# A change to a kernel

A Trainium2 kernel in raw Bass. Each change is traced through the code before it is run; then its result is given, and at the end why.

## The inputs

From the reference program:

~~~python
D_MODEL = 1024
BATCH = 1
SEQ = 256
DEPTH = 2
HEAD_DIM = 64
N_Q_HEADS = 8
N_KV_HEADS = 2
GQA_GROUP = N_Q_HEADS // N_KV_HEADS
WINDOW = 128
ROPE_THETA = 10000.0
RET_HEADS = 4
RET_QK_DIM = 128
RET_V_DIM = 2 * RET_QK_DIM
RET_CHUNK = 128
RET_THETA = 10000.0
D_FF = 4 * D_MODEL
EPS = 1e-6
ATT_Q = N_Q_HEADS * HEAD_DIM
ATT_KV = N_KV_HEADS * HEAD_DIM
RET_QK = RET_HEADS * RET_QK_DIM
RET_V = RET_HEADS * RET_V_DIM
SPLIT_SIZES = (ATT_Q, ATT_KV, ATT_KV, RET_QK, RET_QK, RET_V, RET_V, D_MODEL, D_MODEL)
W_IN = sum(SPLIT_SIZES)
SPLIT_POINTS = tuple(int(v) for v in np.cumsum(SPLIT_SIZES)[:-1])
ATT_WIDTH = D_MODEL // 2
HEAD_DIM_2 = 128
ATT_HEADS = ATT_WIDTH // HEAD_DIM_2
ROT_DIM = HEAD_DIM_2 // 4
ROPE_THETA_2 = 500000.0
MOBA_BLOCK = 256
MOBA_TOPK = 3
Q_CHUNK = 128
POOL_WIDTH = D_MODEL // 2
POOL_WINDOWS = (2, 4, 8, 16)
POOL_GROUPS = len(POOL_WINDOWS)
POOL_GROUP_W = POOL_WIDTH // POOL_GROUPS
EVEN_IN = 4 * ATT_WIDTH + 2 * POOL_WIDTH
S5_STATE = 64
def setup_inputs(seed=0):
    out = dict(first_inputs(seed))
    for name, value in second_inputs(seed + 1).items():
        if name != "x":
            out[name + "_2"] = value
    return out
def setup_inputs(seed=0):
    import zlib
    import numpy as np
    out = dict(_drawn_inputs(seed))
    spreads = {}
    factors = {'o_lam_re_2': 8.0,
     'o_b_re_2': 2.979,
     'o_b_im_2': 3.315,
     'o_c_re_2': 2.919,
     'o_c_im_2': 3.127,
     'o_glu_b_2': 8.0,
     'o_ln_b_2': 8.0}
    for name, (base, spread) in spreads.items():
        noise = np.random.default_rng([zlib.crc32(name.encode()), seed]).standard_normal(out[name].shape)
        drawn = base * np.exp(spread * noise) if base else spread * noise
        out[name] = jnp.asarray(drawn.astype(out[name].dtype))
    for name, factor in factors.items():
        out[name] = (out[name] * factor).astype(out[name].dtype)
    return out
~~~

## The kernel

This version passes the check below. Parts that the changes do not touch are left out, as marked.

~~~python
from contextlib import ExitStack
import concourse.bass as bass
import numpy as np
from concourse import mybir
F32 = mybir.dt.float32
F32R = mybir.dt.float32r
ALU = mybir.AluOpType
ACT = mybir.ActivationFunctionType
AX_X = mybir.AxisListType.X
P = 128
D = 1024
SEQ = 256
DEPTH = 2
T = SEQ // P
KD = D // P
COLS = 512
KP = 4
EPS = 1e-6
FF = 4 * D
F_GROUPS = FF // COLS
HEAD = 64
Q_HEADS = 8
KV_HEADS = 2
PAIRS = Q_HEADS // 2
RET_HEADS = 4
# ... lines 26 to 43 left out
RQ, RK, AQ, AKV, RV0, RV1, RG0, RG1, GA0, GA1, GB0, GB1 = range(12)
W_IN_START = (768, 1280, 0, 512, 1792, 2304, 2816, 3328, 3840, 4352, 4864, 5376)
W_IN_GROUPS = len(W_IN_START)
AKV_WIDTH = 256
# ... lines 48 to 50 left out
PIECE_MLP = PIECE_O + 4
UP_PIECE = [PIECE_MLP] + [PIECE_MLP + 4 * f - 2 for f in range(1, F_GROUPS)]
DOWN_PIECE = [PIECE_MLP + 4 + 4 * f for f in range(F_GROUPS - 1)] + [PIECE_MLP + 4 * F_GROUPS - 2]
ARENA = 19968
PIECES = PIECE_MLP + 4 * F_GROUPS
# ... lines 56 to 59 left out
USES = USE_UP + F_GROUPS
E_PIECE = DEPTH * PIECES
E_OUT_PIECE = E_PIECE + 12
# ... lines 63 to 70 left out
GLU_USE = O_USE + 5
PW_USE = GLU_USE + 2
O_OUT_USE = PW_USE + 1
SU, CA, CB, GC, GD = range(5)
O_START = (0, 1024, 1536, 512, 2048)
# ... lines 76 to 81 stand in the diff
    0, 16, 32, 48, 64, 80, 84, 88, 96, 100, 104)
KEPT_TABLES = ("ident", "minus_half", "odd_group_row", "odd_group_state")
def shape_constants():
    f = np.float32
    part = np.arange(P)
    pos = np.arange(SEQ, dtype=f)
    tabs = {"ident": np.eye(P, dtype=f), "minus_half": np.full((P, 4), -0.5)}
    def by_tile(a):
        return np.concatenate([a[t * P:(t + 1) * P] for t in range(T)], axis=1)
    half = HEAD // 2
    ang = pos[:, None] * (f(10000.0) ** (-np.arange(half, dtype=f) / f(half)))[None]
# ... lines 93 to 104 left out
    before = np.where(part[None, :] > part[:, None], 0.0, NEG)
# ... lines 106 to 116 left out
    at, where = 0, {}
# ... lines 118 to 122 left out
def build_program(nc, ins, consts, where, out):
    ctx = ExitStack()
    with ctx:
        def sb(name, shape, dt=F32):
            return ctx.enter_context(nc.sbuf_tensor(name, shape, dt))
        def sem(name):
            return ctx.enter_context(nc.semaphore(name))
# ... lines 130 to 133 left out
        ident = tab("ident")
        FIRST_TABLES = where[KEPT_TABLES[-1]][1]
        conv_diag = const[:, FIRST_TABLES:FIRST_TABLES + 2 * CHUNK * P].rearrange("p (k c) -> p k c", c=P)
        raw = sb("raw", [P, RAW_RING, KP, COLS])
        w_hi = sb("w_hi", [P, SPLIT_RING, KP, COLS], F32R)
        w_lo = sb("w_lo", [P, SPLIT_RING, KP, COLS], F32R)
        x = sb("x_sb", [P, T, D])
        h = sb("h_sb", [P, T, D])
        hT_hi = sb("hT_hi", [P, KD, SEQ], F32R)
        hT_lo = sb("hT_lo", [P, KD, SEQ], F32R)
# ... lines 144 to 162 left out
        rstd = sb("rstd", [P, NORMS, T])
# ... lines 164 to 257 left out
        bank = ctx.enter_context(nc.psum_tensor("bank", [P, 8, 512], F32))
        OUT = [bank[:, 0, :], bank[:, 1, :]]
        TURN = [bank[:, i, :] for i in (3, 4, 6, 7)]
        ROWS_T = [bank[:, i, :] for i in (6, 7, 3, 4)]
        ACC = [[bank[:, 2, :], bank[:, 3, :]], [bank[:, 4, :], bank[:, 5, :]]]
# ... lines 263 to 273 left out
        raw_landed = [sem(f"raw_landed{i}") for i in range(RAW_RING)]
        hi_ready = sem("hi_ready")
        lo_ready = sem("lo_ready")
        lo_pool_ready = sem("lo_pool_ready")
        piece_used = sem("piece_used")
        out0_done = sem("out0_done")
        out_free = [sem(f"out_free{i}") for i in range(2)]
        dt_spread = sem("dt_spread")
        vec_turned = sem("vec_turned")
        vec_ready = sem("vec_ready")
        sq_done = [sem(f"sq_done{t}") for t in range(T)]
        mean_ready = sem("mean_ready")
# ... lines 286 to 291 stand in the diff
        rot_done = [sem(f"rot_done{t}") for t in range(T)]
        rope_done = [sem(f"rope_done{t}") for t in range(T)]
        ret_turned = sem("ret_turned")
        rqT_ready = sem("rqT_ready")
        rkT_ready = sem("rkT_ready")
# ... lines 297 to 358 left out
        post_ready = sem("post_ready")
# ... lines 360 to 378 left out
        x_final = sem("x_final")
        stored = sem("stored")
# ... lines 381 to 417 left out
        def piece_split(eng, p):
            if p in POOL_PIECES:
                eng.wait_ge(lo_pool_ready, POOL_PIECES.index(p) + 1)
            else:
                eng.wait_ge(lo_ready, p + 1 - sum(i < p for i in POOL_PIECES))
        def whole(eng, n, t):
            if t == 0:
                eng.wait_ge(out0_done, n + 1)
            else:
                eng.wait_ge(piece_used, last_piece(n) + 1)
        def rotate_pairs(eng, o, l, t, tmp):
            for g in (RQ, RK):
                eng.wait_ge(out_free[t], l * USES + g + 1)
            heads = 2 * RET_HEADS
# ... lines 432 to 444 left out
            eng.tensor_tensor(zp[:, :, :, 1], ap[:, :, :, 1], bp[:, :, :, 1], ALU.add).then_inc(rot_done[t], 1)
            eng.wait_ge(rot_done[t], l + 1)
        def rotate_halves(eng, o, l, t, tmp):
            for g in (AQ, AKV):
                eng.wait_ge(out_free[t], l * USES + g + 1)
            heads = Q_HEADS + KV_HEADS
            half = HEAD // 2
# ... lines 452 to 473 left out
        def _(sp):
            for t in range(T):
                sp.dma_start(x[:, t, :], ins["x"][0, t * P:(t + 1) * P, :]).then_inc(x_landed[t], 16)
            n = [0]
            def small_inputs():
                def vector_rows(at, v):
                    v = v.rearrange("(r c) -> r c", c=P)
                    sp.dma_start(rows[at:at + v.shape[0], :], v).then_inc(rows_landed, 16)
# ... lines 482 to 492 left out
                sp.dma_start(log_dt[:, :], ins["o_log_dt_2"].rearrange("a (s g) -> (a s) g", g=2)).then_inc(ldt_landed, 16)
                sp.dma_start(sink[:, :, :].rearrange("p l h -> p (l h)"),
                             ins["sinks"].rearrange("l h -> (l h)").partition_broadcast(P)).then_inc(sink_landed, 16)
            def load(piece):
                if n[0] == RAW_RING:
                    small_inputs()
                if n[0] == 2 * RAW_RING:
                    sp.dma_start(const[:, FIRST_TABLES:], consts[:, FIRST_TABLES:]).then_inc(const_landed, 16)
# ... lines 501 to 503 left out
                sp.dma_start(raw[:, slot, :, 0:piece.shape[2]], piece).then_inc(raw_landed[slot], 16)
                n[0] += 1
            for l in range(DEPTH):
# ... lines 507 to 515 left out
                for f in range(-2, F_GROUPS):
                    if l == DEPTH - 1 and f == 0:
                        for t in range(T):
                            sp.wait_ge(out_free[t], l * USES + USE_UP)
                        sp.dma_start(g_final, ins["g_final"].partition_broadcast(P)).then_inc(gfinal_landed, 16)
                        for b, w in enumerate(("o_b_re_2", "o_b_im_2")):
                            sp.dma_start(b_in[:, b, :, :], ins[w][0].rearrange("(s g) p i -> (g p) s i", g=2)).then_inc(s5_landed, 16)
                        for b, w in enumerate(("o_c_re_2", "o_c_im_2")):
                            sp.dma_start(c_in[:, b, :, :], ins[w][0].rearrange("(j g) o p -> (g o) j p", g=8)).then_inc(s5_landed, 16)
                    if f >= 0:
                        for c in range(2):
                            rows_f = ins["w_down"][l, f * COLS:(f + 1) * COLS, :]
                            load(square_piece(rows_f, c, 0))
                    if f + 2 < F_GROUPS:
                        for half in range(2):
                            load(square_piece(ins["w_up"][l], f + 2, half))
            for g in range(6):
                for half in range(2):
                    load(square_piece(ins["e_w_in_2"][0], (0, 1, 2, 4, 5, 3)[g], half))
                if g == 0:
                    sp.wait_ge(piece_used, E_PIECE)
                    sp.dma_start(pool_w[:, :, :], ins["e_pool_w_2"][0].rearrange("g c d -> c g d")).then_inc(poolw_landed, 16)
            for c in range(2):
                for half in (1, 0):
                    load(square_piece(ins["e_w_out_2"][0], c, half))
            sp.wait_ge(pv2_done, 2)
            sp.dma_start(g_post[0], ins["post_norm_g_2"][0].partition_broadcast(P)).then_inc(gpost_landed[0], 16)
            for g in range(5):
                for half in range(2):
                    load(square_piece(ins["o_w_in_2"][0], O_START[g] // COLS, half))
# ... lines 546 to 548 left out
            for c in range(2):
                for half in range(2):
                    load(square_piece(ins["o_w_out_2"][0], c, half))
                if c == 0:
                    sp.wait_ge(states_ready, HALF)
# ... lines 554 to 562 stand in the diff
                piece_split(pe, p)
            def out_ready(n, t):
                if n > 0:
                    pe.wait_ge(out_free[t], n)
            def products(parts, start, stop, shared=False, rows_hi=None, rows_lo=None):
                for i, (dst, a_hi, a_lo, b_hi, b_lo, rows_moving) in enumerate(parts):
                    first, last_one = start and i == 0, stop and i == len(parts) - 1
# ... lines 570 to 579 left out
                if rows_lo is not None:
                    for i, (dst, a_hi, a_lo, b_hi, b_lo, rows_moving) in enumerate(parts):
                        rows_lo(i)
                        last_one = stop and i == len(parts) - 1
                        if rows_moving:
                            mm = pe.matmul(dst, a_hi, b_lo, start=False, stop=last_one, skip_group_check=shared)
                        else:
                            mm = pe.matmul(dst, a_lo, b_hi, start=False, stop=last_one, skip_group_check=shared)
                return mm
            def rows_turned(turn, k0):
# ... lines 590 to 597 stand in the diff
                        pe.wait_ge(cat_lo, rows_ready[i])
                    s = p % SPLIT_RING
                    for t in range(T):
                        if i == 0:
                            out_ready(n, t)
                        at = slice(t * P, (t + 1) * P)
                        k0 = halves[i] * KP
                        parts = [(OUT[t][:, 0:width], in_hi[:, k0 + kk, at], in_lo[:, k0 + kk, at],
                                  w_hi[:, s, kk, 0:width], w_lo[:, s, kk, 0:width], False) for kk in range(KP)]
                        waits = rows_turned(turn, k0) if turn is not None and t == 0 else {}
                        last = products(parts, i == 0, i == pieces - 1, **waits)
                        if t == 0 and i == pieces - 1:
                            last.then_inc(out0_done, 1)
                    last.then_inc(piece_used, 1)
            def features_out(n, p0, pieces, in_hi, in_lo, turn=None, after=None):
                for i in range(pieces):
                    p = p0 + i
                    piece_ready(p)
                    s = p % SPLIT_RING
                    for j in range(HALF):
                        if i == 0 and j % 2 == 0:
                            out_ready(n, j // 2)
                        at = slice(j * P, (j + 1) * P)
                        dst = OUT[j // 2][:, (j % 2) * SEQ:(j % 2 + 1) * SEQ]
                        parts = [(dst, w_hi[:, s, kk, at], w_lo[:, s, kk, at], in_hi[:, i * KP + kk, :],
                                  in_lo[:, i * KP + kk, :], True) for kk in range(KP)]
                        waits = rows_turned(turn, i * KP) if turn is not None and j == 0 else {}
                        last = products(parts, i == 0 and j % 2 == 0, i == pieces - 1, shared=True, **waits)
                        if j == 1 and i == pieces - 1:
                            last.then_inc(out0_done, 1)
# ... lines 628 to 636 stand in the diff
                        for t in range(T):
                            if k % 2 == 0:
                                pe.wait_ge(ready(t), need(t, i))
# ... lines 640 to 647 stand in the diff
                pe.wait_ge(rows_landed, 16 * 10)
                pe.wait_ge(vec_ready, 1)
                pe.transpose(bank[:, 5, 0:V_ROWS], rows[0:V_ROWS, :], ident[0:V_ROWS, 0:V_ROWS]).then_inc(vec_turned, 1)
                pe.transpose(bank[:, 2, 0:CONV_K * HALF], conv_rows[0:CONV_K * HALF, :],
                             ident[0:CONV_K * HALF, 0:CONV_K * HALF]).then_inc(vec_turned, 1)
                pe.wait_ge(dt_spread, 1)
                pe.transpose(bank[:, 4, 0:S5_TILES], dt_rows[:, :, :].rearrange("s g p -> s (g p)"),
                             ident[0:S5_TILES, 0:S5_TILES]).then_inc(vec_turned, 1)
            def window(l, g):
                if l == 0 and g == 1:
                    turn_vectors()
                if g == 3:
# ... lines 660 to 663 left out
                    for i in range(4):
                        for j in (2 * i, 2 * i + 1):
                            for t in range(T):
                                c = (j % 2) * SEQ + t * P
                                last = pe.transpose(TURN[i][:, c:c + P], z_ret[:, t, j * P:(j + 1) * P], ident)
                        last.then_inc(ret_turned, 1)
                if g == 4:
# ... lines 671 to 673 left out
                    for b, src, n in ((2, z_att, 0), (5, z_att, 2), (3, ak_twice, 0)):
                        for j in range(2):
                            for t in range(T):
                                c = j * SEQ + t * P
                                last = pe.transpose(bank[:, b, c:c + P], src[:, t, (n + j) * P:(n + j + 1) * P], ident)
                        last.then_inc(att_turned, 1)
                if g == 5:
# ... lines 681 to 683 left out
                    for n in range(T):
                        at = slice(n * P, (n + 1) * P)
# ... lines 686 to 698 left out
                        if hd % 2:
                            last.then_inc(kv_done, 1)
                if 5 <= g < 5 + PAIRS:
                    i = g - 5
# ... lines 703 to 712 stand in the diff
                if 6 <= g < 6 + PAIRS:
                    n = l * PAIRS + g - 6
                    pe.wait_ge(probs_ready, n + 1)
                    if g > 6:
                        pe.wait_ge(probsT_even, n)
                        pe.wait_ge(probsT_odd, n)
                    for e in range(2):
                        for b in range(3):
                            last = pe.transpose(bank[:, (2, 5)[e], b * P:(b + 1) * P], probs[:, e, b * P:(b + 1) * P], ident)
                    last.then_inc(probs_turned, 1)
                if 7 <= g < 7 + PAIRS:
# ... lines 724 to 731 left out
                    for e in range(2):
                        kv = (2 * i + e) // (Q_HEADS // KV_HEADS)
                        v_at = slice(640 + kv * HEAD, 640 + (kv + 1) * HEAD)
                        dst = bank[e * HEAD:(e + 1) * HEAD, 3, :]
# ... lines 736 to 757 left out
            def mlp_up(l, f):
                features_out(l * USES + USE_UP + f, l * PIECES + UP_PIECE[f], 2, hT_hi, hT_lo,
                             turn=4 * l + 3 if f == 0 else None)
            def mlp_down(l, f):
                pe.wait_ge(up_lo, 2 * (l * F_GROUPS + f + 1))
                for c in range(2):
                    p = l * PIECES + DOWN_PIECE[f] + c
                    piece_ready(p)
                    s = p % SPLIT_RING
                    for t in range(T):
                        at = slice(t * P, (t + 1) * P)
                        k0 = (f % 2) * HALF
                        parts = [(ACC[t][c], uT_hi[:, k0 + j, at], uT_lo[:, k0 + j, at], w_hi[:, s, j, :], w_lo[:, s, j, :], False)
                                 for j in range(HALF)]
                        last = products(parts, f == 0, f == F_GROUPS - 1)
                    last.then_inc(piece_used, 1)
# ... lines 774 to 785 stand in the diff
                    tokens_out(l * USES + USE_YA + c, l * PIECES + PIECE_A + c, 1, uT_hi, uT_lo)
                turn_rows(h, lambda t: r_ready, lambda t, i: 2 * l + t + 1)
                for c in range(2):
                    tokens_out(l * USES + USE_YB + c, l * PIECES + PIECE_B + 2 * c, 2, hT_hi, hT_lo,
                               turn=4 * l + 1 if c == 0 else None)
                turn_rows(h, lambda t: m_ready, lambda t, i: 4 * l + 2 * (i // 2) + t + 1)
                for c in range(2):
                    tokens_out(l * USES + USE_O + c, l * PIECES + PIECE_O + 2 * c, 2, hT_hi, hT_lo,
                               turn=4 * l + 2 if c == 0 else None)
# ... lines 795 to 797 left out
                for f in range(F_GROUPS):
                    mlp_down(l, f)
                    if f + 2 < F_GROUPS:
                        mlp_up(l, f + 2)
            keep_clock(6, 24)
            turn_rows(h, lambda t: h_ready, lambda t, i: t + 1)
            for g in range(3):
                tokens_out(E_USE + g, E_PIECE + 2 * g, 2, hT_hi, hT_lo, turn=4 * DEPTH if g == 0 else None)
            pe.wait_ge(rope2_done, 2 * T)
            for i in range(4):
                for j in (2 * i, 2 * i + 1):
                    for t in range(T):
                        c = (j % 2) * SEQ + t * P
                        src = (zq, zk)[j // ATT2_HEADS][:, t, (j % ATT2_HEADS) * P:(j % ATT2_HEADS + 1) * P]
                        last = pe.transpose(TURN[i][:, c:c + P], src, ident)
                last.then_inc(qk2_turned, 1)
            features_out(E_USE + 3, E_PIECE + 6, 2, hT_hi, hT_lo)
# ... lines 815 to 873 left out
            def outputs(j):
# ... lines 875 to 877 left out
                for q in range(4):
                    dst = bank[32 * q:32 * q + 32, 2, 0:SEQ]
                    parts = (s5_x[j % 2][0], s5_o[1], s5_o[0], s5_x[j % 2][1])
# ... lines 881 to 926 left out
        def _(act):
            order = Order(act, act_order)
            copy = ACT.Copy
            def split(p):
                if p >= ALL_PIECES:
                    return
                n = AKV_WIDTH if p < DEPTH * PIECES and p % PIECES in (2 * AKV, 2 * AKV + 1) else COLS
                act.wait_ge(raw_landed[p % RAW_RING], 16 * (p // RAW_RING + 1))
                if p >= SPLIT_RING:
                    act.wait_ge(piece_used, p - SPLIT_RING + 1)
                act.activation(w_hi[:, p % SPLIT_RING, :, 0:n], raw[:, p % RAW_RING, :, 0:n], copy).then_inc(hi_ready, 1)
            def step(p):
                split(p + AHEAD)
            def evacuate(n, dst, func=copy, scale=None):
                for t in range(2):
                    whole(act, n, t)
                    d = dst(t)
                    act.activation(d, OUT[t][:, 0:int(np.prod(d.shape[1:]))] if len(d.shape) == 2 else
                                   OUT[t].rearrange("p (a b) -> p a b", b=d.shape[2]),
                                   func, scale=1.0 if scale is None else scale(t)).then_inc(out_free[t], 1)
            def squares(n, t, c):
                act.activation(h[:, t, c * COLS:(c + 1) * COLS], x[:, t, c * COLS:(c + 1) * COLS], ACT.Square,
                               accum_out=ssq[:, n, t, c:c + 1]).then_inc(sq_done[t], 1)
            def turn_hi(ph, gain=None, scale=1.0, banks=range(4)):
                for i in banks:
                    act.wait_ge(turned, 4 * ph + i + 1)
                    if gain is None:
                        last = act.activation(hT_hi[:, 2 * i:2 * i + 2, :].rearrange("p k t -> p (k t)"), ROWS_T[i], copy, scale=scale)
                    else:
                        for k in (2 * i, 2 * i + 1):
                            last = act.activation(hT_hi[:, k, :], ROWS_T[i][:, (k % 2) * SEQ:(k % 2 + 1) * SEQ], copy,
                                                  scale=vec[:, gain + k:gain + k + 1])
                    last.then_inc(turned_hi, 1)
            act.dma_start(const[:, 0:FIRST_TABLES], consts[:, 0:FIRST_TABLES]).then_inc(ident_landed, 16)
            act.dma_start(rows[V_MIX:V_MLP, :], ins["g_mix"].rearrange("l (r c) -> (l r) c", c=P)).then_inc(mix_landed, 16)
            act.wait_ge(vec_turned, 1)
# ... lines 963 to 969 stand in the diff
                act.wait_ge(x_landed[t], 16)
                for c in range(2):
                    squares(0, t, c)
            def vectors_turned():
                act.wait_ge(vec_turned, 4)
                act.activation(vec[:, V_MLP:], bank[:, 5, V_MLP:V_ROWS], copy).then_inc(vec_ready, 1)
                act.activation(conv_w[:, :, :].rearrange("p k j -> p (k j)"), bank[:, 2, 0:CONV_K * HALF], copy).then_inc(vec_ready, 1)
                act.activation(s5_dt[:, :], bank[:, 4, 0:S5_TILES], ACT.Exp).then_inc(vec_ready, 1)
                act.wait_ge(vec_ready, 4)
            def window(l, g):
                if l == 0 and g == 1:
                    vectors_turned()
                if g == 3:
                    for i in range(2):
                        act.wait_ge(ret_turned, 4 * l + i + 1)
                        act.activation(rqT[:, 2 * i:2 * i + 2, :].rearrange("p h t -> p (h t)"), TURN[i], copy)\
                           .then_inc(rqT_ready, 1)
                if g == 4:
                    act.wait_ge(att_turned, 3 * l + 1)
                    act.activation(aqT[:, 0:2, :].rearrange("p i t -> p (i t)"), bank[:, 2, :], copy).then_inc(aqT_first, 1)
                    act.wait_ge(att_turned, 3 * l + 3)
                    act.activation(akT[:, :, :].rearrange("p i t -> p (i t)"), bank[:, 3, :], copy).then_inc(akT_ready, 1)
                if g == 6:
                    for b in range(2):
                        act.wait_ge(kv_done, 2 * l + b + 1)
                        act.activation(kv_state[:, 2 * b:2 * b + 2, :].rearrange("p h e -> p (h e)"), bank[:, 3 + b, :], copy)\
                           .then_inc(kv_ready, 1)
                if 6 <= g < 6 + PAIRS:
# ... lines 998 to 1001 left out
                    act.activation(probsT[:, 0, :], bank[:, 2, 0:384], copy).then_inc(probsT_even, 1)
                if 7 <= g < 7 + PAIRS:
                    i = g - 7
                    act.wait_ge(pv_done, l * PAIRS + i + 1)
                    act.activation(uT_hi[:, i, :], bank[:, 3, 0:SEQ], copy).then_inc(oT_hi, 1)
# ... lines 1007 to 1022 left out
            def group_out(l, g):
# ... lines 1024 to 1026 left out
                def half(t):
# ... lines 1028 to 1040 left out
                elif g in (RG0, RG1):
                    for t in range(T):
                        whole(act, n, t)
                        act.activation(rg_tanh[:, t, :], OUT[t], ACT.Tanh, scale=half(t)).then_inc(tanh_ready, 1)
# ... lines 1045 to 1048 left out
            def mlp_square(l, f):
                n = l * USES + USE_UP + f
                for b in range(2):
                    m = 2 * (l * F_GROUPS + f) + b
                    whole(act, n, b)
                    if f >= 2:
                        act.wait_ge(piece_used, l * PIECES + DOWN_PIECE[f - 2] + 2)
                    if m >= 2:
                        act.wait_ge(up_lo, m - 1)
                    act.activation(relu_buf[:, b, :], OUT[b], ACT.Relu).then_inc(out_free[b], 1)
# ... lines 1059 to 1062 left out
            for l in range(DEPTH):
# ... lines 1064 to 1095 left out
                for c in range(2):
                    for t in range(T):
                        act.wait_ge(x_mlp, 4 * l + 2 * c + t + 1)
                        squares(2 * l + 2, t, c)
                        if l == DEPTH - 1:
                            act.wait_ge(xg_ready, 2 * c + t + 1)
                            act.activation(final_junk[:, 2 * t + c, :], xg[:, t, c * COLS:(c + 1) * COLS], ACT.Square,
                                           accum_out=ssq[:, 2 * DEPTH + 1, t, c:c + 1]).then_inc(sq_done[t], 1)
# ... lines 1104 to 1123 left out
            for i in range(2):
                act.wait_ge(qk2_turned, i + 1)
                act.activation(q2T[:, 2 * i:2 * i + 2, :].rearrange("p h t -> p (h t)"), TURN[i], copy).then_inc(q2T_ready, 1)
# ... lines 1127 to 1139 left out
            for hd in range(2):
                act.wait_ge(probs2_turned, hd + 1)
                act.activation(probs2T[:, hd, :], TURN[hd][:, 0:384], copy).then_inc(probs2T_act, 1)
            def cat_upper(ready, count, dst, src):
                act.wait_ge(ready, count)
                act.activation(dst, src, copy).then_inc(cat_hi, 1)
# ... lines 1146 to 1151 left out
            def post_squares(norm, n, piece, late=()):
                for c in range(2):
                    for i in (2 * c, 2 * c + 1):
                        if piece + i + AHEAD not in late:
                            step(piece + i)
                    for t in range(T):
                        whole(act, n + c, t)
# ... lines 1159 to 1173 stand in the diff
            turn_hi(4 * DEPTH + 1, gain=V_PRE + KD)
            p = O_PIECE
            step(p + 2 * SU)
            step(p + 2 * SU + 1)
# ... lines 1178 to 1190 left out
            def conv_diagonals(chunk):
                act.wait_ge(conv_used, chunk - 1)
                for i in range(CHUNK):
                    j, k = divmod(chunk * CHUNK + i, CONV_K)
                    if j < PE_CONV:
                        last = act.activation(conv_diag[:, (chunk % 2) * CHUNK + i, :], ident, copy, scale=conv_w[:, k, j:j + 1])
                last.then_inc(conv_diag_ready, 1)
            def y_upper(j):
                act.wait_ge(y_ready, j + 1)
                act.activation(hT_hi[:, j, :], y_ssm[:, j, :], copy).then_inc(cat_hi, 1)
# ... lines 1201 to 1212 left out
            act.activation(conv_out[:, 0:PE_CONV, :].rearrange("p j t -> p (j t)"), bank[:, 3, :], copy).then_inc(conv_taken, 1)
# ... lines 1214 to 1221 left out
            for b in range(2):
# ... lines 1223 to 1228 left out
                act.activation(hT_hi[:, HALF + 2 * b:HALF + 2 * b + 2, :], conv_act[:, 2 * b:2 * b + 2, :], copy).then_inc(cat_hi, 1)
# ... lines 1230 to 1238 left out
        def _(dve):
            order = Order(dve, dve_order)
            def split(p):
                if p >= ALL_PIECES or p in POOL_PIECES:
                    return
                n = AKV_WIDTH if p < DEPTH * PIECES and p % PIECES in (2 * AKV, 2 * AKV + 1) else COLS
                s = p % SPLIT_RING
                dve.wait_ge(hi_ready, p + 1)
                dve.tensor_tensor(w_lo[:, s, :, 0:n], raw[:, p % RAW_RING, :, 0:n], w_hi[:, s, :, 0:n].bitcast(F32),
                                  ALU.subtract).then_inc(lo_ready, 1)
            def step(p):
                split(p + AHEAD)
            def row_mean(n, t):
                dve.wait_ge(sq_done[t], 2 * n + 2)
                at = mean[:, n, t:t + 1]
                order.link(dve.tensor_tensor(at, ssq[:, n, t, 0:1], ssq[:, n, t, 1:2], ALU.add))
                dve.tensor_scalar(at, at, 1.0 / D, EPS, ALU.mult, ALU.add).then_inc(mean_ready, 1)
# ... lines 1256 to 1258 left out
            def norm(n):
                for t in range(T):
                    row_scale(n, t)
                    dve.tensor_scalar(h[:, t, :], x[:, t, :], rstd[:, n, t:t + 1], None, ALU.mult).then_inc(h_ready, 1)
            def turn_lo(ph, gain=None, scale=1.0, banks=range(4)):
                for i in banks:
                    dve.wait_ge(turned_hi, 4 * ph + i + 1)
                    for k in (2 * i, 2 * i + 1):
                        last = dve.scalar_tensor_tensor(
                            out=hT_lo[:, k, :], in0=ROWS_T[i][:, (k % 2) * SEQ:(k % 2 + 1) * SEQ],
# ... lines 1269 to 1277 stand in the diff
            dve.tensor_copy(dt_rows[:, :, :], log_dt[:, :].unsqueeze(2).broadcast_to([S5_TILES, 2, S5_STATE]))\
               .then_inc(dt_spread, 1)
            def softmax(l, i):
                n = l * PAIRS + i
# ... lines 1282 to 1284 left out
                for e in range(2):
                    ins_ = dve.scalar_tensor_tensor(out=probs[:, e, :], in0=bank[:, 6 + e, 0:384], scalar=float(HEAD) ** -0.5,
                                                    in1=tab("window"), op0=ALU.mult, op1=ALU.add)
# ... lines 1288 to 1297 left out
                dve.tensor_tensor(sink_gap[:, :, :], s, top[:, :, :], ALU.subtract).then_inc(top_ready, 1)
                dve.wait_ge(exp_done, n + 1)
                order.link(dve.tensor_tensor(den_all[:, :, :], den[:, :, :], sink_exp[:, :, :], ALU.add))
# ... lines 1301 to 1306 left out
            def retention_out(l, t):
                dve.wait_ge(ret_sq, 2 * l + t + 1)
                dve.tensor_scalar(ret_ms[:, t, :], ret_ss[:, t, :], 4.0 / RET_V, 4.0 * EPS, ALU.mult, ALU.add).then_inc(ret_mean, 1)
# ... lines 1310 to 1350 left out
            def gated(c, z, n):
                for t in range(T):
                    whole(dve, n, t)
                    at = slice(c * COLS, (c + 1) * COLS)
                    dve.scalar_tensor_tensor(out=z[:, t, at], in0=z[:, t, at], scalar=1.0, in1=OUT[t],
                                             op0=ALU.add, op1=ALU.mult).then_inc(out_free[t], 1)
# ... lines 1357 to 1367 left out
            for l in range(DEPTH):
# ... lines 1369 to 1373 left out
                dve.tensor_scalar(half_rstd[:, l, :], rstd[:, 2 * l, :], 0.5, None, ALU.mult).then_inc(half_ready, 1)
                for g in range(W_IN_GROUPS):
# ... lines 1376 to 1378 left out
                    if g in (RG0, RG1):
                        for t in range(T):
                            dve.wait_ge(tanh_ready, 4 * l + 2 * (g - RG0) + t + 1)
                            dve.scalar_tensor_tensor(out=z_rg[:, t, (g - RG0) * COLS:(g - RG0 + 1) * COLS], in0=rg_tanh[:, t, :],
                                                     scalar=1.0, in1=OUT[t], op0=ALU.add, op1=ALU.mult).then_inc(out_free[t], 1)
# ... lines 1384 to 1387 left out
                for c in range(2):
# ... lines 1389 to 1392 left out
                    for t in range(T):
                        dve.wait_ge(out_free[t], n + 1)
                        at = slice(c * COLS, (c + 1) * COLS)
                        dve.tensor_tensor(h[:, t, at], z_ga[:, t, at], z_gb[:, t, at], ALU.add).then_inc(m_ready, 1)
                turn_lo(4 * l + 2, scale=0.5)
                for c in range(2):
                    step(p + PIECE_O + 2 * c)
                    step(p + PIECE_O + 2 * c + 1)
                    for t in range(T):
                        whole(dve, l * USES + USE_O + c, t)
                        at = slice(c * COLS, (c + 1) * COLS)
                        dve.tensor_tensor(x[:, t, at], OUT[t], x[:, t, at], ALU.add).then_inc(out_free[t], 1)
                turn_lo(4 * l + 3, gain=V_MLP + KD * l)
# ... lines 1406 to 1413 left out
                for f in range(F_GROUPS - 1):
                    step(p + DOWN_PIECE[f])
                    step(p + DOWN_PIECE[f] + 1)
                    if f + 2 < F_GROUPS:
                        step(p + UP_PIECE[f + 2])
# ... lines 1419 to 1425 stand in the diff
                        dve.scalar_tensor_tensor(out=x[:, t, at], in0=ACC[t][c], scalar=rstd2[:, l, t:t + 1], in1=x[:, t, at],
                                                 op0=ALU.mult, op1=ALU.add).then_inc(x_mlp, 1)
                        if l == DEPTH - 1:
                            if c == 0 and t == 0:
# ... lines 1430 to 1434 left out
            for t in range(T):
                dve.wait_ge(sq_done[t], 2 * (f + 1) + 2)
                order.link(dve.tensor_tensor(mean[:, f:f + 2, t], ssq[:, f:f + 2, t, 0], ssq[:, f:f + 2, t, 1], ALU.add))
                first, second = mean[:, f, t:t + 1], mean[:, f + 1, t:t + 1]
                order.link(dve.tensor_scalar(first, first, 1.0 / D, EPS, ALU.mult, ALU.add))
                order.link(dve.reciprocal(final_inv[:, t:t + 1], first))
                order.link(dve.tensor_tensor(second, second, final_inv[:, t:t + 1], ALU.mult))
                dve.tensor_scalar(second, second, 1.0 / D, EPS, ALU.mult, ALU.add).then_inc(mean_ready, 1)
            for t in range(T):
# ... lines 1444 to 1453 stand in the diff
                z = (zq, zk)[g][:, t, :].rearrange("p (h d) -> p h d", h=ATT2_HEADS)
                z1, z2 = z[:, :, 0:half], z[:, :, half:ROT2]
                cos = tab("att2_cos")[:, t * half:(t + 1) * half].unsqueeze(1).broadcast_to([P, ATT2_HEADS, half])
                sin = tab("att2_sin")[:, t * half:(t + 1) * half].unsqueeze(1).broadcast_to([P, ATT2_HEADS, half])
# ... lines 1458 to 1463 left out
                order.mark(dve.tensor_tensor(z1, r[0], r[1], ALU.subtract))
                dve.tensor_tensor(z2, r[2], r[3], ALU.add).then_inc(rope2_done, 1)
                order.settle()
                dve.wait_ge(rope2_done, T * g + t + 1)
            p = E_PIECE
# ... lines 1469 to 1486 left out
            for hd in range(ATT2_HEADS):
                dve.wait_ge(scores2_done, hd + 1)
                dve.scalar_tensor_tensor(out=probs2[:, hd, :], in0=TURN[hd][:, 0:384], scalar=float(P) ** -0.5,
                                         in1=tab("causal"), op0=ALU.mult, op1=ALU.add).then_inc(scores2_read, 1)
# ... lines 1491 to 1506 left out
            def cat_lower(count, dst, hi, src):
                dve.wait_ge(cat_hi, count)
                dve.tensor_tensor(dst, src, hi.bitcast(F32), ALU.subtract).then_inc(cat_lo, 1)
# ... lines 1510 to 1532 left out
            def post_norm(n, i, use, piece, ready, late=()):
                for c in range(2):
                    for k in ((0,), (1, 2, 3))[c]:
                        step_unless(piece + k, late)
                    if c == 0:
# ... lines 1538 to 1551 stand in the diff
            p = O_PIECE
            dve.memset(conv_in[:, :, 0:CONV_K - 1], 0.0).then_inc(conv_zero, 1)
            dve.wait_ge(s5_tables, 2)
            dve.wait_ge(s5_mats, 5)
            def gate_conv():
# ... lines 1557 to 1560 left out
            def turn_back(j):
# ... lines 1562 to 1572 left out
                order.link(dve.tensor_tensor(x_re, x_re, part, ALU.add))
                dve.tensor_tensor(part, re, sin, ALU.mult).then_inc(drive_read, 1)
                dve.wait_ge(drive_read, j + 1)
                order.link(dve.tensor_tensor(x_im, x_im, part, ALU.subtract))
# ... lines 1577 to 1602 left out
            def outputs(j):
                dve.wait_ge(y_done, j + 1)
                dve.scalar_tensor_tensor(out=y_ssm[:, j, :], in0=su[:, j, :], scalar=vec[:, V_D + j:V_D + j + 1],
                                         in1=bank[:, 2, 0:SEQ], op0=ALU.mult, op1=ALU.add).then_inc(y_ready, 1)
# ... lines 1607 to 1631 left out
            for j in range(HALF):
                dve.wait_ge(cat_hi, 4 + j + 1)
                dve.tensor_tensor(hT_lo[:, j, :], y_ssm[:, j, :], hT_hi[:, j, :].bitcast(F32), ALU.subtract).then_inc(cat_lo, 1)
# ... lines 1635 to 1639 left out
            dve.tensor_scalar(ln_var[:, :], ln_mv[:, :, 1], EPS, None, ALU.add).then_inc(ln_var_ready, 1)
            dve.wait_ge(ln_scale, 1)
            for t in range(T):
                dve.tensor_scalar(conv_tok[:, t, :], bank[:, 4 + t, :], ln_mv[:, t, 0:1], ln_rstd[:, t:t + 1],
                                  ALU.subtract, ALU.mult).then_inc(ln_done, 1)
# ... lines 1645 to 1673 left out
        def _(pool):
            order = Order(pool, pool_order)
            def inverse_root(dst, src, n, done):
                pool.tensor_tensor(dst, src, tab("minus_half")[:, 0:n], ALU.pow).then_inc(done, 1)
# ... lines 1678 to 1687 left out
            def state_space_angles():
# ... lines 1689 to 1695 left out
                pool.tensor_tensor(s[6], s[5], s[13], ALU.add).then_inc(s5_den, 1)
# ... lines 1697 to 1712 left out
                pool.tensor_tensor(s5_cos, s5_cos, s5_tmp, ALU.subtract).then_inc(s5_angles, 1)
            def pool_means():
# ... lines 1715 to 1722 left out
                pool.wait_ge(piece_used, E_PIECE)
# ... lines 1724 to 1730 left out
                pool.tensor_tensor(pool_m[:, :, :], pool_m[:, :, :], pool_in[:, :, POOL_PAD:PW], ALU.subtract).then_inc(pool_mean, 1)
# ... lines 1732 to 1815 left out
            for p in POOL_PIECES:
                pool.wait_ge(hi_ready, p + 1)
                pool.tensor_tensor(w_lo[:, p % SPLIT_RING, :, :], raw[:, p % RAW_RING, :, :],
                                   w_hi[:, p % SPLIT_RING, :, :].bitcast(F32), ALU.subtract).then_inc(lo_pool_ready, 1)
# ... lines 1820 to 1837 left out
~~~

## The check

Each version is built for the chip and then run in the instruction-level simulator with its race detector on. The run must end, and the outputs must be finite and agree with the reference within bounds. A version can fail by a data race, a semaphore race, a deadlock, NaN or inf, wrong values, a read of memory that it has not written, or a refusal by the build. The simulator fills memory that was never written with NaN and refuses most reads of bytes that still belong to an earlier tile. The race detector takes semaphore waits and drains, with what follows from them, as order. Queue order serves between TensorE's matmuls and transposes, except in the row-tile case below; on another engine it does not order a compute instruction's write after an earlier compute instruction's read, whatever the distance. It also counts as data races, when nothing orders them, two engines on one PSUM bank and 32-partition quadrant, reads included; two matmuls from different row tiles of one tiling mode into one bank and quadrant; and two Pool instructions in which different Q7 cores both read or both write the same 16 partitions, the cores being counted from each operand's start partition. A wait on an engine's compute instruction covers its earlier compute instructions. Most reads of SBUF or PSUM bytes last written under another tensor's name are refused, padding included.

## Change 1, to the kernel above

~~~diff
--- before.py
+++ after.py
@@ -76,6 +76,7 @@
 NORMS = 2 * DEPTH + 5
 POOL_PIECES = (O_OUT_PIECE, O_OUT_PIECE + 1)
 RAW_RING = 2
+WARM, WARM_WAIT = 12, 8
 SPLIT_RING = 3
 AHEAD = 2
 V_MIX, V_MLP, V_PRE, V_LRE, V_LIM, V_PSC, V_D, V_GLUB, V_LNG, V_LNB, V_ROWS = (
@@ -286,6 +287,9 @@
         rstd_ready = sem("rstd_ready")
         half_ready = sem("half_ready")
         h_ready = sem("h_ready")
+        warm_zero = sem("warm_zero")
+        first_hi = sem("first_hi")
+        first_lo = sem("first_lo")
         turned = sem("turned")
         turned_hi = sem("turned_hi")
         turned_lo = sem("turned_lo")
@@ -554,9 +558,11 @@
                     sp.dma_start(g_post[1], ins["post_norm_g_2"][1].partition_broadcast(P)).then_inc(gpost_landed[1], 16)
             assert n[0] == ALL_PIECES
             for t in range(T):
-                sp.wait_ge(x_final, t + 1)
-                sp.dma_start(out[0, t * P:(t + 1) * P, :], x[:, t, :]).then_inc(stored, 16)
-            sp.wait_ge(stored, 16 * T)
+                for half in range(2):
+                    to = slice(half * COLS, (half + 1) * COLS)
+                    sp.wait_ge(x_final, 2 * t + half + 1)
+                    sp.dma_start(out[0, t * P:(t + 1) * P, to], x[:, t, to]).then_inc(stored, 16)
+            sp.wait_ge(stored, 16 * 2 * T)
         @block.tensor
         def _(pe):
             def piece_ready(p):
@@ -590,8 +596,8 @@
                 def wait(ready):
                     return lambda i: pe.wait_ge(ready, 4 * turn + (k0 + i) // 2 + 1) if i % 2 == 0 else None
                 return {"rows_hi": wait(turned_hi), "rows_lo": wait(turned_lo)}
-            def tokens_out(n, p0, pieces, in_hi, in_lo, width=COLS, turn=None, halves=(0, 1), rows_ready=None):
-                for i in range(pieces):
+            def tokens_out(n, p0, pieces, in_hi, in_lo, width=COLS, turn=None, halves=(0, 1), rows_ready=None, begin=0):
+                for i in range(begin, pieces):
                     p = p0 + i
                     piece_ready(p)
                     if rows_ready is not None:
@@ -628,9 +634,28 @@
                     last.then_inc(piece_used, 1)
                     if after is not None:
                         after(i)
-            def keep_clock(b, n):
+            def keep_clock(b, n, m=ident):
                 for _ in range(n):
-                    pe.matmul(bank[:, b, 0:P], ident, ident, start=True, stop=True)
+                    pe.matmul(bank[:, b, 0:P], m, m, start=True, stop=True)
+            def first_piece():
+                parts = [(t, kk, slice(t * P, (t + 1) * P)) for kk in range(KP) for t in range(T)]
+                pe.wait_ge(turned_hi, 2)
+                for t, kk, at in parts:
+                    if t == 0 and kk == 0:
+                        pe.wait_ge(first_hi, 1)
+                    if t == 0 and kk == KP // 2:
+                        pe.wait_ge(hi_ready, 1)
+                    pe.matmul(OUT[t], hT_hi[:, kk, at], w_hi[:, 0, kk, :], start=(kk == 0), stop=False)
+                for t, kk, at in parts:
+                    if t == 0 and kk == 0:
+                        pe.wait_ge(first_lo, 1)
+                    if t == 0 and kk == KP // 2:
+                        piece_ready(0)
+                    pe.matmul(OUT[t], hT_hi[:, kk, at], w_lo[:, 0, kk, :], start=False, stop=False)
+                pe.wait_ge(turned_lo, 2)
+                for t, kk, at in parts:
+                    last = pe.matmul(OUT[t], hT_lo[:, kk, at], w_hi[:, 0, kk, :], start=False, stop=False)
+                last.then_inc(piece_used, 1)
             def turn_rows(src, ready, need):
                 for i in range(4):
                     for k in (2 * i, 2 * i + 1):
@@ -640,8 +665,9 @@
                             c = (k % 2) * SEQ + t * P
                             last = pe.transpose(ROWS_T[i][:, c:c + P], src[:, t, k * P:(k + 1) * P], ident)
                     last.then_inc(turned, 1)
+            pe.wait_ge(warm_zero, 1)
+            keep_clock(2, WARM, h[:, 0, 0:P])
             pe.wait_ge(ident_landed, 16)
-            keep_clock(2, 5)
             pe.wait_ge(mix_landed, 16)
             pe.transpose(bank[:, 5, 0:V_MLP], rows[0:V_MLP, :], ident[0:V_MLP, 0:V_MLP]).then_inc(vec_turned, 1)
             def turn_vectors():
@@ -703,10 +729,10 @@
                     n = l * PAIRS + i
                     if n:
                         pe.wait_ge(scores_read, n)
-                    for e in range(2):
-                        rows_e = slice(e * HEAD, (e + 1) * HEAD)
-                        kv = (2 * i + e) // (Q_HEADS // KV_HEADS)
+                    heads = [(e, slice(e * HEAD, (e + 1) * HEAD), (2 * i + e) // (Q_HEADS // KV_HEADS)) for e in range(2)]
+                    for e, rows_e, kv in heads:
                         pe.matmul(bank[:, 6 + e, 0:P], aqT[rows_e, i, 0:P], akT[rows_e, kv, 0:P], start=True, stop=True)
+                    for e, rows_e, kv in heads:
                         last = pe.matmul(bank[:, 6 + e, P:3 * P], aqT[rows_e, i, P:SEQ], akT[rows_e, kv, :],
                                          start=True, stop=True)
                     last.then_inc(scores_done, 1)
@@ -774,12 +800,14 @@
             for l in range(DEPTH):
                 if l == 0:
                     turn_rows(x, lambda t: x_landed[t], lambda t, i: 16)
-                    keep_clock(2, 14)
+                    keep_clock(2, WARM_WAIT)
+                    first_piece()
                 else:
                     turn_rows(x, lambda t: x_mlp, lambda t, i: 4 * (l - 1) + 2 * (i // 2) + t + 1)
                 for g in range(W_IN_GROUPS):
                     tokens_out(l * USES + g, l * PIECES + 2 * g, 2, hT_hi, hT_lo,
-                               width=AKV_WIDTH if g == AKV else COLS, turn=4 * l if g == 0 else None)
+                               width=AKV_WIDTH if g == AKV else COLS, turn=4 * l if g == 0 else None,
+                               begin=1 if l == g == 0 else 0)
                     window(l, g)
                 pe.wait_ge(oT_lo, PAIRS * (l + 1))
                 for c in range(2):
@@ -963,7 +991,10 @@
             act.activation(vec[:, 0:V_MLP], bank[:, 5, 0:V_MLP], copy).then_inc(vec_ready, 1)
             act.wait_ge(vec_ready, 1)
             turn_hi(0, gain=V_MIX, banks=range(2))
-            split(0)
+            act.wait_ge(raw_landed[0], 16)
+            for half, done in ((0, first_hi), (1, hi_ready)):
+                k = slice(half * KP // 2, (half + 1) * KP // 2)
+                act.activation(w_hi[:, 0, k, :], raw[:, 0, k, :], copy).then_inc(done, 1)
             turn_hi(0, gain=V_MIX, banks=range(2, 4))
             split(1)
             for t in range(T):
@@ -1159,15 +1190,15 @@
                         act.activation(sq_junk[:, 2 * t + c, :], OUT[t], ACT.Square,
                                        accum_out=ssq[:, norm, t, c:c + 1]).then_inc(sq_done[t], 1)
             post_squares(2 * DEPTH + 2, E_OUT_USE, E_OUT_PIECE)
-            act.wait_ge(post_ready, 1)
             for c in range(2):
+                act.wait_ge(post_ready, c + 1)
                 squares(2 * DEPTH + 3, 0, c)
             act.wait_ge(s5_turned, 4)
             act.activation(c_mat[:, 0, :, :].rearrange("p j c -> p (j c)"), bank[:, 6, :], copy).then_inc(s5_mats, 1)
             act.activation(c_mat[:, 1, :, :].rearrange("p j c -> p (j c)"), bank[:, 6, :], copy, scale=-1.0).then_inc(s5_mats, 1)
             act.activation(c_mat[:, 2, :, :].rearrange("p j c -> p (j c)"), bank[:, 7, :], copy, scale=-1.0).then_inc(s5_mats, 1)
-            act.wait_ge(post_ready, 2)
             for c in range(2):
+                act.wait_ge(post_ready, 2 + c + 1)
                 squares(2 * DEPTH + 3, 1, c)
             act.activation(b_mat[:, 0, :, :].rearrange("p j c -> p (j c)"), bank[:, 2, :], copy).then_inc(s5_mats, 1)
             act.activation(b_mat[:, 1, :, :].rearrange("p j c -> p (j c)"), bank[:, 5, :], copy).then_inc(s5_mats, 1)
@@ -1269,9 +1300,13 @@
                             scalar=scale if gain is None else vec[:, gain + k:gain + k + 1],
                             in1=hT_hi[:, k, :].bitcast(F32), op0=ALU.mult, op1=ALU.subtract)
                     last.then_inc(turned_lo, 1)
+            dve.memset(h[:, 0, 0:P], 0.0).then_inc(warm_zero, 1)
             dve.wait_ge(vec_ready, 1)
             turn_lo(0, gain=V_MIX, banks=range(2))
-            split(0)
+            for half, upper, done in ((0, first_hi, first_lo), (1, hi_ready, lo_ready)):
+                k = slice(half * KP // 2, (half + 1) * KP // 2)
+                dve.wait_ge(upper, 1)
+                dve.tensor_tensor(w_lo[:, 0, k, :], raw[:, 0, k, :], w_hi[:, 0, k, :].bitcast(F32), ALU.subtract).then_inc(done, 1)
             turn_lo(0, gain=V_MIX, banks=range(2, 4))
             split(1)
             dve.wait_ge(ldt_landed, 16)
@@ -1419,7 +1454,8 @@
                         step(p + UP_PIECE[f + 2] + 1)
                         mlp_square(l, f + 2)
                 for c in range(2):
-                    step(p + DOWN_PIECE[F_GROUPS - 1] + c)
+                    if c == 0 or l < DEPTH - 1:
+                        step(p + DOWN_PIECE[F_GROUPS - 1] + c)
                     dve.wait_ge(piece_used, p + DOWN_PIECE[F_GROUPS - 1] + c + 1)
                     for t in range(T):
                         at = slice(c * COLS, (c + 1) * COLS)
@@ -1444,10 +1480,11 @@
                 dve.wait_ge(rstd_ready, stat_count(f + 1, t))
                 dve.tensor_scalar(h[:, t, :], xg[:, t, :], rstd[:, f, t:t + 1], rstd[:, f + 1, t:t + 1], ALU.mult, ALU.mult)\
                    .then_inc(h_ready, 1)
+            split(E_PIECE + 1)
+            turn_lo(4 * DEPTH, gain=V_PRE)
             for t in range(T):
                 dve.tensor_scalar(x[:, t, :], xg[:, t, :], rstd[:, f, t:t + 1], None, ALU.mult).then_inc(final_scaled, 1)
             dve.memset(pool_in[:, :, 0:POOL_PAD], 0.0).then_inc(pool_zero, 1)
-            turn_lo(4 * DEPTH, gain=V_PRE)
             def rotate_second(g, t):
                 dve.wait_ge(out_free[t], E_USE + g + 1)
                 half = ROT2 // 2
@@ -1538,14 +1575,19 @@
                         dve.wait_ge(gpost_landed[i], 16)
                     at = slice(c * COLS, (c + 1) * COLS)
                     for t in range(T):
-                        dve.wait_ge(sq_done[t], 2 * n + c + 1)
+                        if c == 0:
+                            dve.wait_ge(sq_done[t], 2 * n + 1)
+                        else:
+                            whole(dve, use + 1, t)
                         dve.tensor_tensor(h[:, t, at], OUT[t], g_post[i][:, at], ALU.mult).then_inc(out_free[t], 1)
                         if c == 0:
                             continue
                         row_scale(n, t)
                         dve.wait_ge(out_free[t], use + 2)
-                        dve.scalar_tensor_tensor(out=x[:, t, :], in0=h[:, t, :], scalar=rstd[:, n, t:t + 1], in1=x[:, t, :],
-                                                 op0=ALU.mult, op1=ALU.add).then_inc(ready, 1)
+                        for half in range(2):
+                            to = slice(half * COLS, (half + 1) * COLS)
+                            dve.scalar_tensor_tensor(out=x[:, t, to], in0=h[:, t, to], scalar=rstd[:, n, t:t + 1],
+                                                     in1=x[:, t, to], op0=ALU.mult, op1=ALU.add).then_inc(ready, 1)
             post_norm(2 * DEPTH + 2, 0, E_OUT_USE, E_OUT_PIECE, post_ready)
             norm(2 * DEPTH + 3)
             turn_lo(4 * DEPTH + 1, gain=V_PRE + KD)
~~~

### Trace

1. Inventory, in diff order.
- `WARM, WARM_WAIT = 12, 8`: constants.
- New semaphores `warm_zero`, `first_hi`, `first_lo`.
- SP store: two half rows per token tile, waits on `x_final` 1..4, `stored` to 64.
- `tokens_out` gains `begin`.
- `keep_clock` gains `m`; new `first_piece` (banks 0 and 1, slot 0 of `w_hi`/`w_lo`).
- The warm-up reads `h[:, 0, 0:P]` into bank 2 before `ident_landed`.
- Attention scores: order of four matmuls in banks 6 and 7.
- Layer 0: `keep_clock(2, 8)`, `first_piece()`, `begin=1`.
- ACT: piece 0 split in halves.
- ACT: `post_ready` waits 1, 2, then 3, 4.
- DVE: memset of `h`, halves of the lower split.
- DVE: split of `E_PIECE + 1` moved; `turn_lo(4 * DEPTH)` moved ahead of the `x` scaling.
- DVE `post_norm`: for c = 1 the `sq_done` wait becomes `whole(dve, use + 1, t)`; `x` is written in halves, `ready` twice per t.

2. Store counts. `post_norm` runs t = 0, 1 with two increments each, so `ready` is 1, 2 for t = 0 and 3, 4 for t = 1. SP waits `2 * t + half + 1` = 1, 2, 3, 4. The final wait is 16 * 2 * 2 = 64 for four stores. Consistent, as far as the second `post_norm` call (left out) passes `x_final`.

3. Warm-up. Is `h` written before PE reads it? `dve.memset(h[:, 0, 0:P], 0.0).then_inc(warm_zero, 1)` and `pe.wait_ge(warm_zero, 1)` close that. ACT later writes `h[:, 0, 0:512]` in `squares(0, 0, 0)`; is that ordered after the PE reads? ACT has passed `act.wait_ge(vec_turned, 1)`, incremented by a transpose issued after the warm matmuls, and the wait covers earlier TensorE instructions. Bank 2 is written only by PE in this stretch. `keep_clock(2, WARM_WAIT)` uses `ident` after `ident_landed`. Closed.

4. First piece, upper parts. ACT writes kk 0..1 with `first_hi`, then kk 2..3 with `hi_ready` = 1. PE waits `first_hi` at kk 0 and `hi_ready` at kk = KP // 2 = 2. `hT_hi` for k 0..3 needs banks 0 and 1 of the turn, `turned_hi` 2. DVE waits `first_hi`, writes the lower kk 0..1 with `first_lo`, then waits `hi_ready` 1 and increments `lo_ready` to 1. PE waits `first_lo`, then `piece_ready(0)`, whose `piece_split` waits `lo_ready` 1. `hT_lo` is covered by `turned_lo` 2. `hi_ready` and `lo_ready` each still rise by one for piece 0.

5. Accumulation of the first piece. The first matmul per t has `start=(kk == 0)`: OUT[0] and OUT[1] lie in separate banks 0 and 1, so neither clears the other. The rest have start False. Then `tokens_out(..., begin=1)` runs i = 1 only: `products(parts, i == 0, ...)` has start False and stop True; `out0_done` comes at i == 1 and `piece_used` reaches 1 in `first_piece`, 2 after i = 1. `out_ready` is skipped for i = 1, and for n = 0 it waits on nothing. Does a circular wait arise? DVE does `turn_lo` for banks 0 and 1, the split halves, then `turn_lo` for 2 and 3; PE issued all turns before. ACT mirrors that. No cycle.

6. Scores. New order: bank 6 (rows 0-63), bank 7 (rows 64-127), bank 6, bank 7. Each bank keeps one row tile. The second start=True in bank 6 clears bits, not data, as the Trainium skill's PSUM page states, and columns 0:P are complete by then. `last` is still the final matmul. Closed.

7. Moved split. In the last layer, c = 1 would have split `E_PIECE - 2 + 1 + AHEAD` = `E_PIECE + 1`. That index is now split before `turn_lo(4 * DEPTH)`. ACT's split of that piece needs `piece_used` at E_PIECE + 1 - 3 + 1 = E_PIECE - 1, already reachable from the MLP. PE needs the lower part of `E_PIECE + 1` only in its second piece of group 0, and `turn_lo` is not needed for ACT's upper turn. No cycle in printed lines. The `x` scaling behind `turn_lo` touches neither `hT_lo` nor the turn banks; the consumers of `final_scaled` are left out, but they wait on a count that still arrives.

8. ACT `post_ready` waits. For t = 0, c waits 1, 2; for t = 1, 3, 4. These match the halves written: `squares` c reads x columns c * 512 onward. ACT writes `h[:, t, half c]` as junk while DVE reads `h` for the other half of the same t: half c of `h` was read by the DVE instruction that incremented c + 1. Disjoint halves. Closed.

9. `post_norm`, c = 1. Who reads OUT[t] there? On ACT, `post_squares` does `whole(act, n + c, t)` then `act.activation(sq_junk[:, 2 * t + c, :], OUT[t], ACT.Square, accum_out=...)`, incrementing `sq_done[t]`. On DVE the read is `dve.tensor_tensor(h[:, t, at], OUT[t], g_post[i][:, at], ALU.mult)`. For c = 0 DVE waits `sq_done[t]` at 2n + 1, so ACT's read of bank t is finished. For c = 1 the old value was 2n + 2, also after ACT. Now DVE waits `whole(dve, use + 1, t)`: at t = 0 `out0_done` reaches use + 2, at t = 1 `piece_used` reaches the last piece. ACT waits exactly the same events.

10. Is there an indirect order for c = 1, t = 0? DVE before it steps pieces k = 1, 2, 3, waiting at most for `hi_ready`; those ACT splits are issued before ACT's Square, so such a wait does not cover the Square. ACT's Square waits for nothing from DVE's multiply. In the other direction, `row_scale(n, t)` needs `sq_done` but comes after the multiply. At t = 1, DVE has passed `row_scale(n, 0)`, which covers the Square of t = 0, not that of t = 1, issued later on ACT. So both pairs are unordered on bank 0 and bank 1, all four quadrants. The Trainium skill's PSUM page says two engines reading one bank and quadrant collide, reads included, and the check counts it as a data race.

11. A further consequence: DVE's multiply alone increments `out_free[t]`, to `use + 2`. PE's next use of OUT[t] is released by that count, with ACT's Square possibly still reading bank t. A TensorE write against a ScalarE read is unordered too.

12. Weighing. The first call, `post_norm(2 * DEPTH + 2, 0, ...)`, meets the fault in step 10; both engines are released by the same PE event, so overlap is the likely schedule too. Nothing in the earlier phases (steps 3 to 8) fails. The forecast is a data race from two engines reading OUT[0] or OUT[1] at c = 1.

Verdict before the run: it fails with a data race (chance of passing: 4 in 100).

### Result

The version failed with a data race.

~~~text
PsumBankConflict: PSUM bank conflict (core 0): DVE READ(bank) and the earlier Activation READ(bank) both use PSUM bank 0, partitions 0-31, and nothing orders them: the earlier instruction is Activation instruction #467 and engine DVE is only synchronized with Activation instructions through #466.
Prior Instruction I-8007 : ACT Activation wait:S[out0_done]>=60 out=[dt.float32@arena_set+12800:[[19968, 128], [1, 512]], dt.float32@ssq_set+25:[[36, 128], [1, 1]]] in=[dt.float32@bank_set:[[4096, 128], [1, 512]], 0, 1, 0] func=ActivationFunctionType.Square  update:S[sq_done0]++1
Current Instruction I-9376 : DVE TensorTensor wait:S[out0_done]>=60 out=[dt.float32@h_sb_set+512:[[2048, 128], [1, 512]]] in=[dt.float32@bank_set:[[4096, 128], [1, 512]], dt.float32@arena_set+10752:[[19968, 128], [1, 512]]] op=AluOpType.mult  update:S[out_free0]++1
~~~

## Trying a fix

Step 10 found this fault. In the message, Activation #467 is the Square of OUT[0] at c = 1 and the DVE TensorTensor is the multiply by g_post; both wait only for out0_done at 60, and DVE is synchronized with Activation through #466. The wait on sq_done[t] for c = 1 must return.

~~~diff
--- before.py
+++ after.py
@@ -1576,8 +1576,5 @@
                     at = slice(c * COLS, (c + 1) * COLS)
                     for t in range(T):
-                        if c == 0:
-                            dve.wait_ge(sq_done[t], 2 * n + 1)
-                        else:
-                            whole(dve, use + 1, t)
+                        dve.wait_ge(sq_done[t], 2 * n + c + 1)
                         dve.tensor_tensor(h[:, t, at], OUT[t], g_post[i][:, at], ALU.mult).then_inc(out_free[t], 1)
                         if c == 0:
~~~

With the wait for sq_done[t] at 2n + c + 1, each multiply follows ACT's Square on the same bank, in both calls of post_norm, and out_free[t] again releases the bank only after both reads, which also closes step 11. The counts are those of the passing version, so no new cycle arises. The remaining risk is a second fault behind this one, in the halved stores, the first piece or the moved split, whose left-out consumers cannot be checked. Chance of passing: 82 in 100.

The patched version passed the check.

The run confirms that the restored wait on `sq_done[t]` passes the check with the change's other parts in place; no hunk was tested alone, and the patched version was not run on a chip. The patch cures the fault. It takes back only the change's edit to this wait: at c = 1 ACT's Square and DVE's multiply may no longer overlap on the same bank. The forecast's "in both calls of post_norm" guesses at left-out lines, since only one call is printed.

## Why change 1 failed

The deciding rule is stated by the check and by the Trainium skill's PSUM page: two engines must not access one bank and 32-partition quadrant unordered, reads included. Before the change, `dve.wait_ge(sq_done[t], 2 * n + c + 1)` protected these lines, because at c = 1 it asked for the increment of that very Square.

On a chip. The PSUM page reports that ScalarE and VectorE reads overlapping on one bank and quadrant raise `PSUM_COLLISION` and mostly return wrong data. Both reads here are released by one event, so overlap is likely; this was not run on a chip.

The trace in hindsight. Steps 9 and 10 decided it. The message confirms the pair for bank 0, t = 0; the bank 1 pair was not reported. In step 8, "the DVE instruction that incremented c + 1" fits only t = 0; for t = 1 that instruction brings `post_ready` to 2 + c + 1, which is what ACT waits for, so the step's conclusion stands.

Step 11 was overstated: "A TensorE write against a ScalarE read is unordered too." PE's lines for the next use of `OUT` are left out. The printed chain points the other way for the first call: ACT issues `turn_hi(4 * DEPTH + 1, ...)` after its Squares, so a matmul waiting on that `turned_hi` is ordered after them. The patched version lacks this doubt, because `out_free[t]` then follows `sq_done[t]`.

Step 2 on the second `post_norm` call and step 7 on `final_scaled` rested on left-out lines. The patched version keeps those edits and passed, which settles both under the check.

To carry over. When a wait on another reader of a PSUM bank is replaced by a wait on the bank's producer, check that the two readers on different engines are still ordered, since read against read on one bank and quadrant is a conflict.
